# A change to a kernel

A Trainium2 kernel in Tile. Each change is traced through the code before it is run; then its result is given, and at the end why.

## The inputs

From the reference program:

~~~python
D_MODEL = 1024
BATCH = 1
SEQ = 1024
DEPTH = 1
CHUNK = 64
Q_BLOCK = 128
A_HEADS = 8
A_HEAD_DIM = 64
A_WIDTH = A_HEADS * A_HEAD_DIM
IDX_HEADS = 4
IDX_DIM = 64
TOPK_MAX = 256
REL_BUCKETS = 32
REL_MAX_DIST = 128
SSM_GROUPS = 16
SSM_GROUP_CH = 16
SSM_WIDTH = SSM_GROUPS * SSM_GROUP_CH
SSM_STATE = 64
DT_MIN = 0.001
DT_MAX = 0.1
MEM_TOKENS = 256
MEM_HEADS = 4
MEM_HEAD_DIM = 64
MEM_WIDTH = MEM_HEADS * MEM_HEAD_DIM
N_BRANCHES = 3
FFN_DIM = 2816
NORM_EPS = 1e-6
IN_SPLITS = (A_WIDTH, A_HEAD_DIM, A_HEAD_DIM, IDX_HEADS * IDX_DIM, IDX_DIM, IDX_HEADS,
             SSM_WIDTH, MEM_WIDTH, N_BRANCHES * D_MODEL)
W_IN_COLS = (A_WIDTH + 2 * A_HEAD_DIM + IDX_HEADS * IDX_DIM + IDX_DIM + IDX_HEADS
             + SSM_WIDTH + MEM_WIDTH + N_BRANCHES * D_MODEL)
kernel_name = 'hybrid_dsa_s5_memory_macaron_block'
~~~

The reference program's inputs, by name, type and shape:

~~~text
x: float32 [1, 1024, 1024]
mem: float32 [1, 256, 1024]
ffn1_norm: float32 [1, 1024]
ffn1_w_in: float32 [1, 1024, 5632]
ffn1_w_out: float32 [1, 2816, 1024]
mix_norm: float32 [1, 1024]
w_in: float32 [1, 1024, 4548]
a_q_gain: float32 [1, 64]
a_k_gain: float32 [1, 64]
rel_bias: float32 [32, 8]
w_o_a: float32 [1, 512, 1024]
ssm_lambda_re: float32 [1, 16, 64]
ssm_lambda_im: float32 [1, 16, 64]
ssm_log_dt: float32 [1, 16]
ssm_b_re: float32 [1, 16, 64, 16]
ssm_b_im: float32 [1, 16, 64, 16]
ssm_c_re: float32 [1, 16, 16, 64]
ssm_c_im: float32 [1, 16, 16, 64]
ssm_d: float32 [1, 256]
w_glu: float32 [1, 256, 2048]
mem_norm: float32 [1, 1024]
w_mem_kv: float32 [1, 1024, 512]
m_q_gain: float32 [1, 64]
m_k_gain: float32 [1, 64]
w_o_m: float32 [1, 256, 1024]
w_out: float32 [1, 1024, 1024]
ffn2_norm: float32 [1, 1024]
ffn2_w_in: float32 [1, 1024, 5632]
ffn2_w_out: float32 [1, 2816, 1024]
final_norm: float32 [1, 1024]
~~~

## The kernel

This version passes the check below. Parts that the changes do not touch are left out, as marked.

~~~python
from contextlib import ExitStack, contextmanager
import concourse.bass as bass
import concourse.tile as tile
from concourse import mybir
from concourse._compat import with_exitstack
F32 = mybir.dt.float32
F16 = mybir.dt.float16
BF = mybir.dt.bfloat16
I32 = mybir.dt.int32
AF = mybir.ActivationFunctionType
OP = mybir.AluOpType
AX = mybir.AxisListType
PSUM = bass.MemoryType.PSUM
DRAM = bass.MemoryType.DRAM
P = 128
S = 1024
D = 1024
ND = D // P
HT = 512
FFN = 2816
NF = FFN // P
# ... lines 22 to 26 left out
LOG2E = 1.4426950408889634
LN2_HI, LN2_LO = 0.693359375, -2.12194440054690581e-4
MAGIC = 12582912.0
EXP_C = (1.0 / 5040, 1.0 / 720, 1.0 / 120, 1.0 / 24, 1.0 / 6, 0.5, 1.0)
GELU_A, GELU_B = 0.044715, 0.7978845608028654
# ... lines 32 to 37 stand in the diff
           (244, 248, 8), (248, 249, 7), (249, 250, 6), (250, 251, 5), (251, 252, 4), (252, 253, 3),
           (253, 254, 2), (254, 255, 1), (255, 256, 0), (256, 257, 17), (257, 258, 18), (258, 259, 19),
           (259, 260, 20), (260, 261, 21), (261, 262, 22), (262, 263, 23), (263, 267, 24), (267, 271, 25),
           (271, 278, 26), (278, 287, 27), (287, 301, 28), (301, 319, 29), (319, 346, 30), (346, 384, 31)]
def sp(ap):
    return ap.rearrange("p (a t) -> p a t", a=2)
class Engine:
    def __init__(self, model, name, engine):
        self.model, self.name, self.engine = model, name, engine
# ... lines 47 to 54 left out
class Model:
    ENGINES = ("tensor", "vector", "scalar", "gpsimd", "sync")
    GRAIN = 2048
    def __init__(self, nc):
        self.nc = nc
        self.t = {n: 0.0 for n in self.ENGINES}
        self.dma, self.end = 0.0, 0.0
        self.wrote, self.used, self.last, self.slots, self.ring, self.free = {}, {}, {}, {}, {}, set()
        for n in self.ENGINES:
            setattr(self, n, Engine(self, n, getattr(nc, n)))
    def tile(self, t, bufs):
        ring = self.slots.setdefault(t.tensor.slot_key(), [])
        ring.append(t.tensor.name)
        if len(ring) > bufs:
            self.ring[t.tensor.name] = self.last.get(ring[-bufs - 1], 0.0)
        return t
    def grains(self, ap):
# ... lines 72 to 75 left out
        lo = (ap.offset % row if row else ap.offset) * size
        hi = lo + sum((c - 1) * st for st, c in list(ap.ap)[1:]) * size
# ... lines 78 to 89 left out
        sbuf = all(a.space == bass.MemoryType.SB for a in [out] + ins)
# ... lines 91 to 94 left out
    def count(self, e, op, aps, acc):
# ... lines 96 to 104 left out
        if op == "dma_start":
# ... lines 106 to 108 left out
            end, e = self.dma + 2.2, "dma"
        else:
            end = self.t[e] = at + self.cost(e, op, out, ins, acc is not None) + (0.093 if acc is not None and e == "scalar" else 0.0)
# ... lines 112 to 122 left out
class Sched:
    AHEAD = 3.0
    def __init__(self, model):
        self.model = model
        self.threads, self.ev, self.fired, self.stream = [], {}, [], None
# ... lines 128 to 132 left out
    def fire(self, name):
        self.fired.append(name)
# ... lines 135 to 143 left out
        m.end = self.t
# ... lines 145 to 174 left out
class Seg:
    def __init__(self, parts, nk, cols, rows=None, mul=1.0, base=None, k0=0):
        self.parts, self.nk, self.cols, self.rows, self.mul, self.base, self.k0 = parts, nk, cols, rows, mul, base, k0
        self.n = nk * cols
    def ready(self, t):
        return self.rows is None or self.rows.n >= self.k0 + self.nk and t >= self.rows.at[self.k0 + self.nk - 1]
    def cuts(self):
        n, m = (self.n, S) if self.rows is None else (self.nk, max(1, S // 2 // self.cols))
        return [(c, min(n, c + m)) for c in range(0, n, m)]
    def of_rows(self, a):
        return a[:, self.k0:self.k0 + self.nk]
class WBlock:
    def __init__(self, kb, segs, uses):
        self.kb, self.segs, self.uses, self.takes = kb, segs, uses, 1
        self.n = sum(g.n for g in segs)
        self.stage, self.at = 0, 0.0
        self.steps, self.mark = [(self.load, None)], {"load": 1}
        for g in segs:
            self.steps += [(self.square, g, c0, c1) for c0, c1 in g.cuts()]
        self.mark["square"] = self.first = len(self.steps)
        for i, g in enumerate(segs):
            if g.rows is not None:
                self.steps.append((self.weigh, g))
            self.steps.append((self.scale, g))
            self.mark["scale", i] = len(self.steps)
            self.steps += [(self.split, g, c0, c1) for c0, c1 in g.cuts()]
            self.mark["split", i] = len(self.steps)
        self.last = len(self.steps)
    def load(self, _):
        kb, nc = self.kb, self.kb.nc
# ... lines 205 to 213 left out
    def square(self, g, c0, c1):
        kb, nc = self.kb, self.kb.nc
        if c0 == 0:
            g.ss = kb.small.tile([P, 3], F32, name="wss", tag="wss", bufs=8)
# ... lines 218 to 231 left out
        kb, nc = self.kb, self.kb.nc
        j = kb.small.tile([P, g.nk], F32, name="wj", tag="wj", bufs=2)
        nc.vector.scalar_tensor_tensor(j, g.rq, 1.0, g.of_rows(g.rows.inv2), op0=OP.mult, op1=OP.mult,
                                       accum_out=g.ss[:, 0:1])
    def scale(self, g):
        kb, nc = self.kb, self.kb.nc
        t = kb.small.tile([P, 3], F32, name="wsc", tag="wsc", bufs=12)
        kb.cross_pow2(g.ss, g.nss, t)
        g.s, g.inv = t[:, 1:2], t[:, 2:3]
# ... lines 241 to 247 left out
        self.inv = self.segs[0].inv
    def split(self, g, c0, c1):
        kb, nc = self.kb, self.kb.nc
# ... lines 251 to 254 left out
        hl = self.parts[:, 2 * g.o:2 * g.o + 2 * n]
        h, l = hl[:, 0:n], hl[:, n:2 * n]
        g.hl = hl.rearrange("p (j k c) -> p j k c", j=2, k=g.nk)
# ... lines 258 to 265 left out
        self.hl = self.segs[0].hl
    def taking(self):
        f, *a = self.steps[self.stage]
        return f == self.split and a[0] is self.segs[0] and a[1] == 0
# ... lines 270 to 276 left out
    def go(self, mark=None):
        upto = self.last if mark is None else self.mark[mark]
        while self.stage < upto:
            self.step()
    def step(self):
        m = self.kb.nc
        f, *a = self.steps[self.stage]
        end, m.end = m.end, 0.0
        f(*a)
        self.stage += 1
        self.at, m.end = m.end, max(end, m.end if f == self.split else 0.0)
class Use:
    def __init__(self, uses):
        self.uses = uses
# ... lines 291 to 298 stand in the diff
        self.steps = [(self.load, None), (self.square, 0), (self.square, 1), (self.scale, 0), (self.split, 0, 0)]
        self.first, self.mark = 3, {"load": 1, "square": 3, "head": 5}
        self.steps += [(self.split, 0, 1), (self.split, 1, 0), (self.split, 1, 1)]
        self.last = len(self.steps)
    @property
    def uses(self):
        return sum(u.uses for u in self.use)
    def load(self, _):
        kb, nc = self.kb, self.kb.nc
        self.f = nc.tile(kb.wst.tile([P, 4 * self.HALF], F32, name="wf", tag="wf"), 2)
        for i, src in enumerate(self.src):
            o = self.f[:, 2 * i * self.HALF:2 * (i + 1) * self.HALF]
            nc.sync.dma_start(o.rearrange("p (k c) -> p k c", k=ND), src.rearrange("(k p) c -> p k c", p=P))
    def a(self, i):
        return self.f[:, i * self.HALF:(i + 1) * self.HALF]
    def can_sum(self, t):
        i, p = self.summed, self.prev
        if i > 1 or self.stage == 0 or self.kb.sums is None or t < self.load_at:
            return False
        return p is None or p.stage >= (6, 8)[i] and p.summed == 2
    def sum(self):
        kb, nc, i = self.kb, self.kb.nc, self.summed
        H = self.HALF
        end, nc.end = nc.end, 0.0
        self.s[i] = kb.sums.tile([P, 2 * H], F32, name="wsum", tag=f"wsum{i}")
        x, y = self.s[i][:, 0:H], self.s[i][:, H:2 * H]
        sub = lambda o, a, b: nc.gpsimd.tensor_tensor(o, a, b, op=OP.subtract)
        if i == 0:
            nc.gpsimd.tensor_tensor(x, self.a(2), self.a(3), op=OP.add)
            sub(y, x, self.a(0))
        else:
            sub(x, self.a(0), self.a(2))
            sub(y, self.a(1), self.s[0][:, H:2 * H])
        self.summed += 1
        self.sums_at[i], nc.end = nc.end, end
    def square(self, i):
        kb, nc = self.kb, self.kb.nc
        if i == 0:
            self.ss = kb.small.tile([P, 3], F32, name="wss", tag="wss", bufs=8)
        n = 2 * self.HALF
        nc.scalar.activation(kb.junk(n), self.f[:, i * n:(i + 1) * n], AF.Square, accum_out=self.ss[:, i:i + 1])
    def scale(self, _):
        kb, nc = self.kb, self.kb.nc
        t = kb.small.tile([P, 3], F32, name="wsc", tag="wsc", bufs=12)
        kb.cross_pow2(self.ss, 2, t)
        self.sc, self.inv = t[:, 1:2], t[:, 2:3]
        nc.vector.tensor_scalar(self.inv, t[:, 0:1], INV_MUL, self.base, op0=OP.mult, op1=OP.mult)
    def split(self, i, j):
# ... lines 347 to 355 stand in the diff
        if j == 1:
            while self.summed <= i:
                self.sum()
            c0, src = 2 * H if i == 0 else H, self.s[i]
        else:
            c0, src = 0, self.f[:, 0:2 * H] if i == 0 else self.a(3)
        h, l = (x[:, c0:c0 + src.shape[1]] for x in self.hl[i])
        nc.scalar.activation(h, src, AF.Copy, scale=self.sc)
        nc.vector.scalar_tensor_tensor(l, src, self.sc, h, op0=OP.mult, op1=OP.subtract)
    def form(self, name):
        i, j = self.FORMS[name]
# ... lines 367 to 378 stand in the diff
        return m.t["vector"] if self.steps[self.stage][0] == self.scale else max(m.t["scalar"], m.t["vector"])
    def step(self):
        f = self.steps[self.stage][0]
        WBlock.step(self)
        if f == self.load:
            self.load_at = self.at
class Stream:
    BACKLOG = 3.0
    def __init__(self, sched):
        self.sched, self.blocks, self.seen, self.pos, self.ring = sched, [], -1, {}, []
    def add(self, blocks):
        for b in blocks:
            self.pos[id(b)] = len(self.blocks)
            self.blocks.append(b)
    def begin(self, w, segs=None):
        i = self.pos[id(w)]
        if i > self.seen + 1:
            yield f"block{i - 1}"
        if i > self.seen:
            assert i == self.seen + 1
            self.seen = i
            self.sched.ev[f"block{i}"] = self.sched.t
        w.go(("split", segs - 1) if isinstance(segs, int) else segs)
    @staticmethod
    def end(w):
        w.uses -= 1
    def room(self):
        return len(self.ring) < 3 or self.ring[-3].uses == 0
    def take(self, user, n):
        assert self.room()
        self.ring.append(user)
        kb = self.kb
        return kb.nc.tile(kb.whl.tile([P, n], F16, name="wh", tag="wh"), 3)
    def prep(self):
        m = self.sched.model
        t = self.sched.t
        for j in range(max(self.seen, 0), min(self.seen + 4, len(self.blocks))):
# ... lines 416 to 419 left out
            while 0 < b.stage < b.last and b.can(t) and b.behind(m) < t + self.BACKLOG:
                if b.taking() and not (self.room() and (j == 0 or self.blocks[j - 1].takes == 0)):
                    break
                b.step()
# ... lines 424 to 431 stand in the diff
    def put(self, k, src, mul=None):
        self.late += [self.steps(k, src, mul)]
        self.more()
    def more(self):
        self.late = [g for g in self.late if next(g, 0) is None]
    def flush(self):
        while self.late:
            self.more()
# ... lines 440 to 446 stand in the diff
        inv = self.inv[:, k:k + 1]
        if mul is None:
            nc.vector.tensor_scalar(inv, t[:, 1:2], INV_MUL, None, op0=OP.mult)
        else:
            nc.vector.tensor_scalar(inv, t[:, 1:2], INV_MUL, mul, op0=OP.mult, op1=OP.mult)
        nc.vector.tensor_tensor(self.inv2[:, k:k + 1], inv, inv, op=OP.mult)
        nc.scalar.activation(hl[:, 0], src, AF.Copy, scale=t[:, 2:3])
        yield None
        nc.vector.scalar_tensor_tensor(hl[:, 1], src, t[:, 2:3], hl[:, 0], op0=OP.mult, op1=OP.subtract)
        self.n, self.at[k] = k + 1, nc.t["vector"] + 0.12
    def x(self, half):
        return lambda i, k: self.t[k][:, i, half * HT:(half + 1) * HT]
class Builder:
    def __init__(self, ctx, tc):
        self.ctx, self.tc, self.nc = ctx, tc, Model(tc.nc)
        en = ctx.enter_context
        self.const = en(tc.tile_pool(name="const", bufs=1))
        self.small = en(tc.tile_pool(name="small", bufs=2))
        self.wst = en(tc.tile_pool(name="wst", bufs=2))
        self.whl = en(tc.tile_pool(name="whl", bufs=3))
        self.tmp = en(tc.tile_pool(name="tmp", bufs=2))
        self.ps, self.rings = None, {}
# ... lines 469 to 475 stand in the diff
        self.ones_b = self.const.tile([P, P], BF, name="ones_b")
        nc.vector.memset(self.ones_b, 1.0)
        io = self.t2("io").bitcast(I32)[:, 0:P]
        nc.gpsimd.iota(io, pattern=[[1, P]], base=0, channel_multiplier=-1)
        self.ident = self.const.tile([P, P], F32, name="ident")
        nc.vector.tensor_scalar(self.ident, io, 0.0, None, op0=OP.is_equal)
        self.ident_b = self.const.tile([P, P], BF, name="ident_b")
        nc.vector.tensor_copy(self.ident_b, self.ident)
        self.ident_h = self.const.tile([P, P], F16, name="ident_h")
        nc.vector.tensor_copy(self.ident_h, self.ident)
        nc.scalar.activation(self.junk(1), self.ones[:, 0:1], AF.Square)
    def junk(self, n):
        return self.small.tile([P, S], F16, name="junk", tag="junk", bufs=1)[:, 0:n]
    def junk2(self, n):
        return self.small.tile([P, 256], F16, name="junk2", tag="junk2", bufs=1)[:, 0:n]
    @contextmanager
    def psum(self, name, mm, ms, lg=0, ao=0):
        with self.tc.tile_pool(name=name, bufs=1, space=PSUM) as self.ps:
            self.n_ps = {"mm": mm, "ms": ms, "lg": lg, "ao": ao}
            yield self.ps
    def bank(self, tag, dt=F32):
        n = self.n_ps[tag]
        t = self.nc.tile(self.ps.tile([P, 2048 // mybir.dt.size(dt)], dt, name=tag, tag=tag, bufs=n), n)
        self.rings[tag] = t.tensor.slot_key()
        return t
    def due(self, tag):
        ring, n = self.nc.slots.get(self.rings.get(tag), []), self.n_ps[tag]
        return self.nc.last.get(ring[-n], 0.0) if len(ring) >= n else 0.0
    def mm(self):
        return self.bank("mm")
    def ms(self):
        return self.bank("ms")
    def t2(self, name):
        return self.nc.tile(self.tmp.tile([P, HT], F32, name=name, tag="t2", bufs=4), 4)
# ... lines 510 to 520 left out
        for _ in range(3):
# ... lines 522 to 556 left out
    def load_gains(self, gains):
        nc = self.nc
        n = len(gains)
        rows = self.small.tile([n * ND, P], F32, name="grow", bufs=1)
# ... lines 561 to 567 left out
        ss = self.small.tile([P, n], F32, name="gss", bufs=1)
# ... lines 569 to 576 left out
        nc.vector.tensor_scalar(self.ginv, a, INV_MUL, None, op0=OP.mult)
        self.gs = self.const.tile([P, n, ND], F32, name="gs")
# ... lines 579 to 614 left out
            turn(0, k, ("lg", "mm", "ms")[k % 3], act if k % 2 else nc.vector.tensor_copy)
# ... lines 616 to 655 left out
    def norm_split(self, xa, half, sums, gi, name, xs=None):
# ... lines 657 to 659 left out
        yield from self.rstd_row(sums(), out)
        r = out[0]
        hv = self.hview(xa)
        hs = {}
        for k in range(ND + 1):
            if k < ND:
                hs[k] = self.t2("hs")
                nc.vector.scalar_tensor_tensor(sp(hs[k]), xa[:, k, :, half] if xs is None else sp(xs[k]), self.gs[:, gi, k:k + 1], sp(r),
                                               op0=OP.mult, op1=OP.mult)
            if k:
                o = hv[:, k - 1, :, half * HT:(half + 1) * HT]
                nc.scalar.activation(o[:, 0], hs[k - 1], AF.Copy)
                (nc.vector if k % 2 else nc.gpsimd).tensor_tensor(o[:, 1], hs.pop(k - 1), o[:, 0], op=OP.subtract)
                if k == 2:
                    soon = nc.end
                if k == ND:
                    self.sched.ev[f"h{name}.{half}"] = soon
                yield max(self.sched.t, nc.t["vector"] - 2.5) if half else None
    def norm_forms(self, xa, half, sums, gi, name, F):
        nc = self.nc
        yield f"x{name}.{half}"
        out = []
        yield from self.rstd_row(sums(), out)
# ... lines 683 to 742 stand in the diff
            nc.scalar.activation(sp(ss), x, AF.Square)
        else:
            sq = self.t2("sq")
            nc.scalar.activation(sp(sq), x, AF.Square)
            nc.vector.tensor_tensor(ss, ss, sq, op=OP.add)
    def matmul3(self, out, w, x, nk, swap=False, ks=None):
        nc = self.nc
        for k in range(nk) if ks is None else ks:
            for i, (a, b) in enumerate(((0, 0), (1, 0), (0, 1)) if swap else ((0, 0), (0, 1), (1, 0))):
                nc.tensor.matmul(out, w(a, k), x(b, k), start=k == 0 and i == 0, stop=k == nk - 1 and i == 2)
    @staticmethod
    def head_order(n):
        o = [(0, 0), (1, 0), (0, 1), (1, 1)]
        return o + [(i, h) for i in range(2, n) for h in range(2)]
    @staticmethod
    def tail_order(n, m):
# ... lines 759 to 767 stand in the diff
    def rows_block(self, w, rows, uses, cuts):
# ... lines 769 to 777 stand in the diff
        r0, r1 = chunks[-1]
        b.append([self.out_block(w, rows, 4, r0) if d == 0 else self.rows_block(w, rows, 4, [(r0, r1 - r0)])
                  for d, w in enumerate(cols)])
        order = []
        for (r0, r1), blocks in zip(chunks, b):
            order += a[max(r0 + 1, 0) if r0 else 0:min(r1 + 1, NF)] + blocks
        return a, b, order
    def ffn_in(self, name, pool, a, rows, xa, before=None):
        nc = self.nc
        hv = self.hview(xa)
        gt = {}
        for i, (f, half) in enumerate(self.head_order(NF)):
# ... lines 790 to 792 left out
            yield from self.stream.begin(w)
            g, u = self.mm(), self.bank("lg")
            for j, out in ((0, g), (1, u)):
                for k0 in range(0, ND, 4):
                    self.matmul3(out, lambda i, k: w.hl[:, i, k, j * P:(j + 1) * P],
# ... lines 798 to 806 left out
            si = self.t2("si")
# ... lines 808 to 813 left out
    def ffn_strassen(self, name, rows, a, b, F, ring, early, chunks, xd):
        nc = self.nc
        C = HT // 2
# ... lines 817 to 823 left out
        def begin(f, c, tiles, gt):
            w = a[f]
            yield from self.stream.begin(w, "head")
            v = lambda g, j: g.rearrange("p (h a t) -> p a h t", h=2, a=2)[:, j, c.start // C:c.stop // C]
            return dict(w=w, c=c, gt=[v(gt, j) for j in range(2)], **dict(zip(("a", "u2", "u3", "si"), tiles)))
# ... lines 829 to 833 left out
        def m1(s):
            s["b1"] = self.mm()
            product(s, "b1", "A11", "B11", False)
            nc.scalar.activation(s["a"], s["b1"][:, s["c"]], AF.Copy)
        def m2(s):
            product(s, "b1", "A12", "B21", True)
            nc.scalar.activation(s["si"], s["b1"][:, s["c"]], AF.Silu, scale=s["w"].inv)
        def body(s, with2, ev=lambda form: None):
            w = s["w"]
            w.go()
            yield ev("T2")
            s["b2"], s["b3"] = self.bank("lg"), self.bank("ao")
            product(s, "b2", "S2", "T2", False)
            add(s, "u2", "b2", "a")
            yield ev("T1")
            product(s, "b3", "S1", "T1", False)
            yield None
            if with2:
                m2(s)
                yield None
            if s["c"].stop == HT:
                w.use[0].uses -= 1
            yield ev("T3")
            product(s, "b2", "S3", "T3", True)
            add(s, "u3", "b2", "a")
            rows.more()
            yield ev("T4")
            s["b4"] = self.bank("lg")
            add(s, "a", "b3", "u3")
            product(s, "b4", "A22", "T4", False)
            add(s, "u3", "b4", "u3")
            out_half(s, 0, "u3", "si")
            yield ev("B22")
            product(s, "b3", "S4", "B22", True)
            if s["c"].stop == HT:
                w.use[1].uses -= 1
            add(s, "u2", "b3", "u2")
            nc.scalar.activation(s["u2"], s["u2"], AF.Silu, scale=w.inv)
            out_half(s, 1, "a", "u2")
            yield None
        def put(f, gt):
            rows.put(f, gt, a[f].inv)
            rows.flush()
        def out(blocks, r0, r1):
            xo = {}
            def x_in(i):
                if i < 2 * ND:
                    xo[i] = ring("xo")
                    nc.scalar.dma_start(xo[i], xd[i // 2, i % 2])
            x_in(0)
            for i in range(2 * ND):
                x_in(i + 1)
                w, c = blocks[i // 4], i // 2 % 2 * P
                yield from self.stream.begin(w)
                g, acc, x, t = w.segs[0], self.mm(), rows.x(i % 2), xo.pop(i)
                for k0 in range(0, g.nk, 4):
                    self.matmul3(acc, lambda j, k: g.hl[:, j, k, c:c + P], lambda j, k: x(j, r0 + k), g.nk,
                                 ks=range(k0, min(k0 + 4, g.nk)))
                    yield None
# ... lines 893 to 918 stand in the diff
            yield None
            yield from body(s, True)
            if f == chunks[n][1] and n < len(chunks) - 1:
                yield from out(b[n], *chunks[n])
                n += 1
            put(f, gt)
    def out_stage(self, blocks, rows, new_xo, xd_in, per, m, done, first=1, cut=(0, HT), between=None):
        nc = self.nc
        xo = {}
        order = [(d, half, slice(0, HT)) for d, half in self.tail_order(ND, m)]
        d, half, _ = order.pop()
        order += [(d, half, slice(c0, c1)) for c0, c1 in zip(cut, cut[1:])]
        def x_in(i):
            if i < len(order) and order[i][:2] not in xo:
                t = xo[order[i][:2]] = new_xo()
                nc.scalar.dma_start(t, xd_in[order[i][:2]])
        accs = {}
        def begun(n, d, half, s):
            w = blocks[d // per]
            c = (d % per) * P
            yield from self.stream.begin(w, 1)
            acc, x, t = self.mm()[:, s], rows.x(half), xo[d, half][:, s]
# ... lines 941 to 952 left out
        def ended(n, more):
# ... lines 954 to 965 left out
            end, x, t = self.bank("lg")[:, s], rows.x(half), xo[d, half][:, s]
            g1 = w.segs[1]
# ... lines 968 to 981 left out
    def keep_x(self, name, xa, ss, xd_out):
        nc = self.nc
        def done(d, half, _, acc, w, xo):
            nc.vector.scalar_tensor_tensor(xa[:, d, :, half], sp(acc), w.inv, sp(xo), op0=OP.mult, op1=OP.add)
            nc.sync.dma_start(sp(xd_out[d, half]), xa[:, d, :, half])
            self.square_add(ss[half], xa[:, d, :, half], d == 0)
            if d == ND - 1:
                self.sched.fire(f"x{name}.{half}")
            yield None
        return done
    def bias_strip(self, rel_bias, pool):
# ... lines 993 to 1006 left out
        for lo, hi, b in BUCKETS:
# ... lines 1008 to 1012 left out
        up = pool.tile([P, 8, 256], F32, name="rup")
        nc.sync.dma_start(up, bass.AP(tensor=br.tensor, offset=br.offset, ap=[[1, P], [384, 8], [1, 256]]))
# ... lines 1015 to 1030 left out
    def key_parts(self, pool, k, n, out, scale=None):
# ... lines 1032 to 1041 left out
        for j in range(2):
# ... lines 1043 to 1046 left out
            src = pt[:, 0:n * P]
            if len(o.shape) > 2:
                src = src.rearrange("p (i h n) -> p i h n", i=2, h=n // 2)
            nc.scalar.activation(o, src, AF.Copy)
            yield None
    def mem_kv(self, pool, mem, w):
# ... lines 1053 to 1057 left out
        ss = self.small.tile([P, 2], F32, name="mss", bufs=1)
# ... lines 1059 to 1111 left out
    def s5_load(self, pool, lam_re, lam_im, log_dt, b_re, b_im, c_re, c_im, d):
        nc = self.nc
        NQ, C = 8, 16
        tile_ = lambda n, sh: pool.tile(sh, F32, name="p" + n)
        rows, ldt, d_t = tile_("rows", [16, P]), tile_("ldt", [8, 2]), tile_("d", [16, 16])
# ... lines 1117 to 1127 left out
    def s5_params(self, pool):
        nc = self.nc
        NQ, L, C = 8, 8, 16
# ... lines 1131 to 1137 left out
        rows, ldt, bs, cs_in, d_t = self.s5_in
# ... lines 1139 to 1176 left out
        nc.scalar.activation(cth, th, AF.Sin, scale=0.5)
# ... lines 1178 to 1243 left out
        for kk in range(L):
# ... lines 1245 to 1344 left out
        for half in range(2):
# ... lines 1346 to 1424 left out
        hi, lo, e = tile_("hi"), tile_("lo"), tile_("e")
# ... lines 1426 to 1449 left out
        nc.vector.tensor_scalar(e, hi, 32768.0, 2.0, op0=OP.is_ge, op1=OP.mult)
        nc.vector.scalar_tensor_tensor(lo, lo, -1.0, e, op0=OP.add, op1=OP.add)
        nc.vector.tensor_scalar(e, lo, 0.0, None, op0=OP.is_lt)
        nc.vector.scalar_tensor_tensor(e, lo, 65536.0, e, op0=OP.is_ge, op1=OP.subtract)
        nc.vector.tensor_tensor(hi, hi, e, op=OP.add)
# ... lines 1455 to 1609 left out
        for half in range(2):
# ... lines 1611 to 1629 left out
        for half in range(2):
# ... lines 1631 to 1695 left out
        st = {}
# ... lines 1697 to 1736 left out
    def attention(self, strip, xf, qT, kT, v):
# ... lines 1738 to 1743 left out
        st, zs, done, todo = {}, {}, [], []
# ... lines 1745 to 1796 left out
        def turn(i):
# ... lines 1798 to 1801 left out
            cols = []
# ... lines 1803 to 1827 left out
    def in_turn(self, n, logits, exps, turn, mix, out, need=None):
        t = self.nc.t
        end, turned, mixed = {}, {}, {}
# ... lines 1831 to 1851 left out
    def mixer_blocks(self, w_in, w_glu, w_o_a, w_o_m, w_out, gi):
        base = self.ginv[:, gi:gi + 1]
# ... lines 1854 to 1869 left out
    def mixer(self, w, xa, ss, xd_in, xd_out, after):
        nc, tc, sched = self.nc, self.tc, self.sched
        hv = self.hview(xa)
        en = ExitStack()
        mx = self.mx = en.enter_context(tc.tile_pool(name="mx", bufs=1))
# ... lines 1875 to 1892 left out
        def side():
            with tc.tile_pool(name="ix", bufs=1) as pool:
# ... lines 1895 to 1901 left out
            with tc.tile_pool(name="ma", bufs=1) as pool:
                yield from self.mem_attention(pool, qmS)
            with tc.tile_pool(name="s5", bufs=1) as pool:
                yield from self.s5_side(pool, w["y"])
            self.at = yx.enter_context(tc.tile_pool(name="at", bufs=1)).tile([P, 12 * HT], F32, name="at")
# ... lines 1907 to 1916 left out
        def gate(b, c, j, d):
# ... lines 1918 to 1951 left out
        room = lambda i, n: xf[:, i * HT:(i + n) * HT].rearrange("p (j t) -> p j t", j=n)
# ... lines 1953 to 1956 left out
        self.stream.BACKLOG = 3
        g_in(0)
        g_in(1)
        late = []
        for n in range(2 * ND):
# ... lines 1962 to 1966 left out
            gb, ga = self.bank("lg"), self.mm()
# ... lines 1968 to 1990 left out
            self.matmul3(po, lambda i, k: wa.hl[:, i, k, c:c + P], heads(qS, half), 4, ks=range(2, 4))
            self.stream.end(b)
            if half == 0:
                mt[d] = room(9 + 2 * (d % 3), 2)
            def rest(d=d, half=half, wa=wa, po=po, ta=ta, sb=sb):
                m = mt[d][:, half]
                nc.scalar.activation(m, po, AF.Copy, scale=wa.inv)
                nc.vector.scalar_tensor_tensor(m, ta, 1.0, m, op0=OP.add, op1=OP.mult)
                nc.gpsimd.tensor_tensor(m, m, sb, op=OP.add)
                if half == 1:
                    w["m"].put(d, mt[d].rearrange("p h t -> p (h t)"))
            late.append(rest)
            yield None
        w["out"][0].go(("split", 0))
        late.pop()()
        self.stream.BACKLOG = 3
        nc.free.add(xa.tensor.name)
        en.close()
        xo, F = after()
        xo = iter([xo[i % len(xo)] for i in range(2 * ND)])
        for h in range(2):
# ... lines 2012 to 2020 stand in the diff
                turn(*late.pop())
        def turn(d, half, c, xn):
            n = (c.stop - c.start) // P
            t0 = (half * HT + c.start) // P
            pt = self.bank("lg")
# ... lines 2026 to 2032 left out
            nc.vector.tensor_tensor(xt[:, t0:t0 + n, d * P:(d + 1) * P], pt[:, 0:n * P].rearrange("p (i n) -> p i n", i=n),
                                    gb[:, None, d * P:(d + 1) * P].to_broadcast([P, n, P]), op=OP.mult)
            if d == ND - 2:
                sums[half] = self.vss[:, 4 * half:4 * half + 4]
                nc.vector.tensor_scalar(sums[half], self.row_sums(ss[half]), 1.0 / D, EPS, op0=OP.mult, op1=OP.add)
            if d == ND - 1:
                i0 = c.start // P
                nc.vector.scalar_tensor_tensor(v, v, 1.0 / D, sums[half][:, i0:i0 + n], op0=OP.mult, op1=OP.add)
# ... lines 2041 to 2048 left out
        def done(d, half, c, acc, w, xo):
            xn = self.t2("xn")
            nc.vector.scalar_tensor_tensor(xn[:, c], acc, w.inv, xo, op0=OP.mult, op1=OP.add)
            if d < ND - 1:
                self.square_add(ss[half], sp(xn), d == 0)
            late.append((d, half, c, xn))
            yield None
        return done, between
@with_exitstack
def tile_hybrid_block(ctx, tc, x, mem, ffn1_norm, ffn1_w_in, ffn1_w_out, mix_norm, w_in, a_q_gain, a_k_gain, rel_bias,
# ... lines 2059 to 2061 left out
    ctx.enter_context(tc.manual_schedule())
    kb = Builder(ctx, tc)
    nc, const, sched, stream = kb.nc, kb.const, kb.sched, kb.stream
    ctx.enter_context(kb.psum("ps", 2, 3, 2, 1))
    xa = const.tile([P, ND, 2, 2, HT // 2], F32, name="xa")
    nc.free.add(xa.tensor.name)
    ss = [const.tile([P, HT], F32, name=f"ss{h}") for h in range(2)]
    xd = [kb.dram.tile([ND, 2, P, HT], F32, name=f"xd{i}") for i in range(3)]
    for n in ("vs", "mvs"):
        setattr(kb, n, const.tile([P, 3], F32, name=n))
    for n in ("kss", "vss"):
# ... lines 2073 to 2080 stand in the diff
    stream.add(a1 + b1 + order + order2)
    st, ld = ExitStack(), ExitStack()
    pa = st.enter_context(tc.tile_pool(name="g1", bufs=1))
    g1.pool = pa
    lp = ld.enter_context(tc.tile_pool(name="ld", bufs=1))
    xt = [lp.tile([P, D], F32, name="xt", tag="xt", bufs=S // P) for i in range(S // P)]
    x_in = lambda e, i: e.dma_start(xt[i], x[0, i * P:(i + 1) * P])
# ... lines 2088 to 2096 left out
    def setup():
        xs = [pa.tile([P, 2, HT], F32, name="xs", tag=f"G{i}") for i in range(10, 2, -1)]
        xs = [[xs[4 * h + k // 2][:, k % 2] for k in range(ND)] for h in range(2)]
        v = [kb.small.tile([P, 4], F32, name="xv", tag="xv", bufs=2) for _ in range(2)]
        norm = [kb.norm_split(xa, h, lambda h=h: v[h], 0, "1", xs[h]) for h in range(2)]
        sched.add(norm[1], 0)
        yield from kb.load_x(xs, xd[0], xt, v, gains, norm[0])
        ld.close()
        kb.gga, kb.ca = kb.head_gains(a_q_gain, a_k_gain, "ga")
        kb.ggm, kb.cm = kb.head_gains(m_q_gain, m_k_gain, "gm")
        with tc.tile_pool(name="si", bufs=1) as pool:
            kb.s5_load(pool, ssm_lambda_re[0], ssm_lambda_im[0], ssm_log_dt[0], ssm_b_re[0], ssm_b_im[0], ssm_c_re[0],
                       ssm_c_im[0], ssm_d[0])
            with tc.tile_pool(name="sv", bufs=1) as pool:
                yield from kb.mem_kv(pool, mem[0], w_mem_kv[0])
            with tc.tile_pool(name="su", bufs=1) as pool:
                yield from kb.bias_strip(rel_bias, pool)
            with tc.tile_pool(name="sw", bufs=1) as pool:
                yield from kb.s5_params(pool)
        sched.fire("setup")
        yield None
    def before(f):
        if f == 12 and g1.pool is pa:
            yield "setup"
            g1.pool = st.enter_context(tc.tile_pool(name="g2", bufs=1))
    def main():
        yield from kb.ffn_in("1", pa, a1, g1, xa, before)
        for h in range(2):
            sched.add(kb.norm_split(xa, h, lambda h=h: kb.row_sums(ss[h]), 1, "2"), 0)
        xo = lambda: pa.tile([P, 2, HT], F32, name="xo", tag="gt", bufs=2)[:, 0]
        yield from kb.out_stage(b1, g1, xo, xd[0], 1, 2, kb.keep_x("2", xa, ss, xd[1]))
        st.close()
        with ExitStack() as en:
# ... lines 2130 to 2162 stand in the diff
    sched.run()
_INS = ["x", "mem", "ffn1_norm", "ffn1_w_in", "ffn1_w_out", "mix_norm", "w_in", "a_q_gain", "a_k_gain", "rel_bias",
        "w_o_a", "ssm_lambda_re", "ssm_lambda_im", "ssm_log_dt", "ssm_b_re", "ssm_b_im", "ssm_c_re", "ssm_c_im",
        "ssm_d", "w_glu", "mem_norm", "w_mem_kv", "m_q_gain", "m_k_gain", "w_o_m", "w_out", "ffn2_norm",
        "ffn2_w_in", "ffn2_w_out", "final_norm"]
_OUTS = [((1, S, D), "float32")]
def kernel(**inputs):
    import numpy as _np
    import concourse.bacc as _bacc
# ... lines 2172 to 2178 stand in the diff
        arrays[f"in_{name}_dram"] = a
        args.append(nc.dram_tensor(f"in_{name}_dram", a.shape, _mybir.dt.from_np(a.dtype), kind="ExternalInput").ap())
    for i, (shape, dtype) in enumerate(_OUTS):
        dt = _mybir.dt.from_np(_np.dtype(dtype))
        args.append(nc.dram_tensor(f"out_{i}_dram", shape, dt, kind="ExternalOutput").ap())
# ... lines 2184 to 2186 left out
    got = tuple(r.results[0][f"out_{i}_dram"] for i in range(len(_OUTS)))
    return got[0]
~~~

## The check

Each version is built for the chip and then run in the instruction-level simulator with its race detector on. The run must end, and the outputs must be finite and agree with the reference within bounds. A version can fail by a data race, a semaphore race, a deadlock, NaN or inf, wrong values, a read of memory that it has not written, or a refusal by the build. The simulator fills memory that was never written with NaN and refuses most reads of bytes that still belong to an earlier tile. Tile gives a tile its slot at its first write; tiles of one tag take their slots in the order in which the code first writes them, while other ready work may be reordered; a deadlock over slots is found when the kernel is built. The race detector takes semaphore waits and drains, with what follows from them, as order. Queue order serves between TensorE's matmuls and transposes, except in the row-tile case below; on another engine it does not order a compute instruction's write after an earlier compute instruction's read, whatever the distance. It also counts as data races, when nothing orders them, two engines on one PSUM bank and 32-partition quadrant, reads included; two matmuls from different row tiles of one tiling mode into one bank and quadrant; and two Pool instructions in which different Q7 cores both read or both write the same 16 partitions, the cores being counted from each operand's start partition. A wait on an engine's compute instruction covers its earlier compute instructions. Most reads of SBUF or PSUM bytes last written under another tensor's name are refused, padding included.

## Change 1, to the kernel above

~~~diff
--- before.py
+++ after.py
@@ -32,6 +32,7 @@
 LAG = 0.8
 TOPK, TOPK_ORDER = 256, (2, 3, 4, 5, 7, 6)
 TOPK_ACT, TOPK_DVE = ((7, 6, 5),), (2, 3, 4)
+PLAIN = 2
 ATT_ORDER = (0, 1, 2, 3, 4, 5, 6, 7)
 UNSEEN, NEG, UNDER, P_SCALE = -1e30, -(2.0 ** 100), -3e38, 1024.0
 BUCKETS = [(165, 192, 14), (192, 210, 13), (210, 224, 12), (224, 233, 11), (233, 240, 10), (240, 244, 9),
@@ -291,8 +292,8 @@
 class SBlock(WBlock):
     HALF = ND // 2 * P
     FORMS = {"A11": (0, 0), "A12": (0, 1), "S1": (0, 2), "S2": (0, 3), "A22": (1, 0), "S3": (1, 1), "S4": (1, 2)}
-    def __init__(self, kb, gate, up, base, extra=None):
-        self.kb, self.src, self.base, self.extra, self.takes = kb, (gate, up), base, extra, 1 if extra else 2
+    def __init__(self, kb, gate, up, base):
+        self.kb, self.src, self.base, self.takes = kb, (gate, up), base, 2
         self.use, self.hl, self.prev = [Use(1), Use(1)], [None, None], None
         self.stage, self.at, self.load_at = 0, 0.0, 0.0
         self.summed, self.sums_at, self.s = 0, [0.0, 0.0], [None, None]
@@ -347,9 +348,7 @@
         kb, nc = self.kb, self.kb.nc
         H = self.HALF
         n = (4, 3)[i] * H
-        if j == 0 and i == 1 and self.extra:
-            self.hl[i] = self.extra(n)
-        elif j == 0:
+        if j == 0:
             hl = kb.stream.take(self.use[i], 2 * n)
             self.hl[i] = hl[:, 0:n], hl[:, n:2 * n]
             self.takes -= 1
@@ -367,12 +366,10 @@
         return lambda q, k: self.hl[i][q][:, j * self.HALF + k * P:j * self.HALF + (k + 1) * P]
     def taking(self):
         f, *a = self.steps[self.stage]
-        return f == self.split and a[1] == 0 and not (a[0] and self.extra)
+        return f == self.split and a[1] == 0
     def can(self, t):
         f, *a = self.steps[self.stage]
         if f == self.split and a[1] and (self.summed <= a[0] or t < self.sums_at[a[0]]):
-            return False
-        if f == self.split and a[0] and self.extra and self.kb.late_room is None:
             return False
         return t >= self.at and (f != self.scale or t >= self.kb.due("ms"))
     def behind(self, m):
@@ -424,8 +421,9 @@
             while isinstance(b, SBlock) and b.can_sum(t) and m.t["gpsimd"] < t + self.BACKLOG:
                 b.sum()
 class Rows:
-    def __init__(self, kb, nk, tag, pool=None, slot=None):
-        self.kb, self.nk, self.tag, self.pool, self.t, self.slot = kb, nk, tag, pool, {}, slot or (lambda k: k)
+    def __init__(self, kb, nk, tag, pool=None, room=None):
+        self.kb, self.nk, self.tag, self.pool, self.t = kb, nk, tag, pool, {}
+        self.room = room or (lambda k: self.pool.tile([P, 2, S], F16, name=tag, tag=f"{tag}{k}"))
         self.inv = kb.const.tile([P, nk], F32, name=tag + "i")
         self.inv2 = kb.const.tile([P, nk], F32, name=tag + "j")
         self.n, self.at, self.late = 0, {}, []
@@ -440,7 +438,7 @@
     def steps(self, k, src, mul):
         kb, nc = self.kb, self.kb.nc
         t = kb.small.tile([P, 3], F32, name="rsc", tag="rsc", bufs=4)
-        hl = self.t[k] = self.pool.tile([P, 2, S], F16, name=self.tag, tag=f"{self.tag}{self.slot(k)}")
+        hl = self.t[k] = self.room(k)
         nc.scalar.activation(kb.junk(S), src, AF.Square, accum_out=t[:, 0:1])
         yield None
         kb.pow2(t[:, 0:1], t[:, 1:2], t[:, 2:3])
@@ -469,7 +467,7 @@
         self.dram = en(tc.tile_pool(name="dram", bufs=1, space=DRAM))
         self.sched = Sched(self.nc)
         self.stream = self.sched.stream = Stream(self.sched)
-        self.stream.kb, self.sums, self.late_room = self, None, None
+        self.stream.kb, self.sums = self, None
         nc = self.nc
         self.ones = self.const.tile([P, P], F32, name="ones")
         nc.vector.memset(self.ones, 1.0)
@@ -683,60 +681,46 @@
         r = out[0]
         K, C = ND // 2, HT // 2
         X = lambda i, j, k=slice(0, K): xa[:, i * K + k.start:i * K + k.stop, j, half]
-        def norm(k):
-            x = xa[:, k, :, half]
-            nc.vector.scalar_tensor_tensor(x, x, self.gs[:, gi, k:k + 1], sp(r), op0=OP.mult, op1=OP.mult)
         def parts(form, x, k=slice(0, K)):
-            hi, lo = (F[form][:, k, j, half * C:(half + 1) * C] for j in range(2))
+            hi, lo = (F["B12", half][:, k, j] if form == "B12" else F[form][:, k, j, half * C:(half + 1) * C]
+                      for j in range(2))
             nc.scalar.activation(hi, x, AF.Copy)
-            return lambda: nc.vector.tensor_tensor(lo, x, hi, op=OP.subtract)
-        def done(form):
-            self.sched.ev[f"f{name}.{half}.{form}"] = nc.t["vector"]
-        def pace():
-            return max(self.sched.t, nc.t["vector"] - 2.5) if half else None
+            return lambda e: e.tensor_tensor(lo, x, hi, op=OP.subtract)
+        def pace(d=2.5):
+            return max(self.sched.t, nc.t["vector"] - d)
+        late, soon = [], None
+        for k in range(0, ND, 2):
+            for q in (k, k + 1):
+                x = xa[:, q, :, half]
+                nc.vector.scalar_tensor_tensor(x, x, self.gs[:, gi, q:q + 1], sp(r), op0=OP.mult, op1=OP.mult)
+            i, kk = k // K, slice(k % K, k % K + 2)
+            los = [parts(f"B{i + 1}{j + 1}", X(i, j, kk), kk) for j in range(2)]
+            los[0](nc.vector)
+            los[1](nc.gpsimd)
+            soon = soon or nc.end
+            yield pace() if half else None
+        self.sched.ev[f"h{name}.{half}"] = soon
+        yield "forms"
         sub = lambda e, o, x, y: e.tensor_tensor(o, x, y, op=OP.subtract)
-        for i, form in enumerate(("B11", "B21")):
-            for k in range(K):
-                norm(i * K + k)
-            lo = parts(form, X(i, 0))
-            if i == 0:
-                yield pace()
-                lo()
-                done(form)
-                sub(nc.vector, X(0, 0), X(0, 1), X(0, 0))
-                continue
-            yield pace()
-            t2 = []
-            for k in (slice(0, 2), slice(2, 4)):
-                t = self.t2("hs").rearrange("p (k t) -> p k t", k=2)
-                sub(nc.vector, t, X(1, 1, k), X(0, 0, k))
-                t2.append((k, t))
-            lo()
-            done(form)
-            yield pace()
+        sub(nc.vector, X(0, 0), X(0, 1), X(0, 0))
         sub(nc.gpsimd, X(0, 1), X(1, 1), X(0, 1))
-        los = [parts("T2", t, k) for k, t in t2]
-        hi1 = parts("T1", X(0, 0))
-        for lo in los:
-            lo()
-        for k, t in t2:
-            sub(nc.gpsimd, X(1, 0, k), X(1, 0, k), t)
-        done("T2")
-        yield pace()
-        hi3 = parts("T3", X(0, 1))
-        hi1()
-        done("T1")
-        yield pace()
-        hi22 = parts("B22", X(1, 1))
-        hi4 = parts("T4", X(1, 0))
-        hi3()
-        done("T3")
-        yield pace()
-        hi4()
-        done("T4")
-        yield pace()
-        hi22()
-        done("B22")
+        yield pace(0.5)
+        lo = parts("T1", X(0, 0))
+        sub(nc.vector, X(1, 1), X(1, 1), X(0, 0))
+        yield pace(0.5)
+        lo(nc.vector)
+        lo = parts("T2", X(1, 1))
+        yield pace(0.5)
+        lo(nc.vector)
+        sub(nc.vector, X(1, 0), X(1, 0), X(1, 1))
+        yield pace(0.5)
+        lo = parts("T3", X(0, 1))
+        lo(nc.gpsimd)
+        yield pace(0.5)
+        lo = parts("T4", X(1, 0))
+        yield pace(0.5)
+        lo(nc.vector)
+        self.sched.ev[f"f{name}.{half}"] = self.sched.t
     def square_add(self, ss, x, first):
         nc = self.nc
         if first:
@@ -759,9 +743,10 @@
         o = [(i, h) for i in range(n - m) for h in range(2)]
         return o + [(i, h) for h in range(2) for i in range(n - m, n)]
     def ffn_blocks(self, w_in, w_out, gi, rows):
-        a = [WBlock(self, [Seg([(0, w_in[:, f * P:(f + 1) * P]), (P, w_in[:, FFN + f * P:FFN + (f + 1) * P])], ND, 2 * P,
-                               base=self.ginv[:, gi:gi + 1])], 2) for f in range(NF)]
+        a = [self.in_block((w_in[:, f * P:(f + 1) * P], w_in[:, FFN + f * P:FFN + (f + 1) * P]), gi) for f in range(NF)]
         return a, [self.out_block(w_out[:, d * P:(d + 1) * P], rows, 2) for d in range(ND)]
+    def in_block(self, cols, gi):
+        return WBlock(self, [Seg([(0, cols[0]), (P, cols[1])], ND, 2 * P, base=self.ginv[:, gi:gi + 1])], 2)
     def out_block(self, w, rows, uses, first=0):
         n = rows.nk - 2
         return self.rows_block(w, rows, uses, ((first, n - first), (n, 2)))
@@ -769,9 +754,10 @@
         return WBlock(self, [Seg([(0, w[k0 * P:(k0 + nk) * P])], nk, w.shape[1], rows, mul=0.5, k0=k0)
                              for k0, nk in cuts], uses)
     def sblocks(self, w_in, w_out, gi, rows, chunks):
-        a = [SBlock(self, w_in[:, f * P:(f + 1) * P], w_in[:, FFN + f * P:FFN + (f + 1) * P], self.ginv[:, gi:gi + 1],
-                    (lambda n: self.late_room(n)) if f == 1 else None) for f in range(NF)]
-        for p, q in zip(a, a[1:]):
+        cols = lambda f: (w_in[:, f * P:(f + 1) * P], w_in[:, FFN + f * P:FFN + (f + 1) * P])
+        a = [self.in_block(cols(f), gi) if f < PLAIN else SBlock(self, *cols(f), self.ginv[:, gi:gi + 1])
+             for f in range(NF)]
+        for p, q in zip(a[PLAIN:], a[PLAIN + 1:]):
             q.prev = p
         cols = [w_out[:, 2 * d * P:2 * (d + 1) * P] for d in range(ND // 2)]
         b = [[self.rows_block(w, rows, 4, [(r0, r1 - r0)]) for w in cols] for r0, r1 in chunks[:-1]]
@@ -893,26 +879,36 @@
                 self.stream.end(w)
                 nc.vector.scalar_tensor_tensor(t, acc, g.inv, t, op0=OP.mult, op1=OP.add)
                 nc.sync.dma_start(xd[i // 2, i % 2], t)
-        tiles = [early(f) for f in range(2)]
-        for half in range(2):
-            ev = lambda form: f"f{name}.{half}.{form}"
-            c = slice(half * C, (half + 1) * C)
-            st = []
-            for f in range(2):
-                if f == 0:
-                    yield ev("B11")
-                st.append((yield from begin(f, c, *tiles[f])))
-                m1(st[f])
-                yield None
-            for f in range(2):
-                yield ev("B21") if f == 0 else None
-                m2(st[f])
-            for f in range(2):
-                yield from body(st[f], False, ev)
-        for f in range(2):
-            put(f, tiles[f][1])
+        gts = [early(f) for f in range(PLAIN)]
+        for i, (f, half) in enumerate(self.head_order(PLAIN)):
+            if i in (0, 2):
+                yield f"h{name}.{half}"
+            w = a[f]
+            yield from self.stream.begin(w)
+            if i == 2:
+                self.sums = F["pool"]
+            if i == 3:
+                self.sched.fire("forms")
+            banks = self.mm(), self.bank("lg")
+            for j in range(2):
+                for bank, c in zip(banks, (0, P)):
+                    x = lambda q, k: (F["B12", half][:, k % 4, q] if (j, k // 4) == (1, 0) else
+                                      F[f"B{k // 4 + 1}{j + 1}"][:, k % 4, q, half * C:(half + 1) * C])
+                    self.matmul3(bank[:, j * C:(j + 1) * C], lambda p, k: w.hl[:, p, k, c:c + P], x, ND)
+                    yield None
+            self.stream.end(w)
+            si = self.t2("si")
+            nc.scalar.activation(si, banks[0], AF.Silu, scale=w.inv)
+            nc.vector.scalar_tensor_tensor(gts[f][:, half * HT:(half + 1) * HT], banks[1], w.inv, si, op0=OP.mult, op1=OP.mult)
+            yield None
+            if half == 1:
+                rows.put(f, gts[f])
+                rows.flush()
         n = 0
-        for f in range(2, NF):
+        for f in range(PLAIN, NF):
+            if f == PLAIN:
+                for half in range(2):
+                    yield f"f{name}.{half}"
             gt = ring("gt")
             s = yield from begin(f, whole, [ring("post") for _ in range(4)], gt)
             m1(s)
@@ -2012,9 +2008,8 @@
             sched.add(self.norm_forms(xa, h, lambda h=h: self.row_sums(ss[h]), 2, "3", F), 0)
         yield from self.out_stage(w["out"], w["m"], lambda: next(xo), xd_in, 2, 4, self.keep_x("3", xa, ss, xd_out), 4)
         m3.close()
-    def final(self, xa, ss, gb, out):
-        nc = self.nc
-        xt = xa.rearrange("p k a h t -> p (k a h t)").rearrange("p (i n) -> p i n", i=S // P)
+    def final(self, xt, ss, gb, out):
+        nc = self.nc
         late, sums = [], {}
         def between():
             if late:
@@ -2073,8 +2068,8 @@
         setattr(kb, n, const.tile([P, 8], F32, name=n))
     kb.wi = const.tile([P, 2, 8, 4], F32, name="wi")
     kb.ginv = const.tile([P, 5], F32, name="ginv")
-    chunks = [(0, 8), (8, 15), (15, 22)]
-    g1, g2 = Rows(kb, NF, "G"), Rows(kb, NF, "H", slot=lambda k: k - max(r0 for r0, _ in chunks if r0 <= k))
+    chunks = [(0, 11), (11, 22)]
+    g1, g2 = Rows(kb, NF, "G"), Rows(kb, NF, "H")
     a1, b1 = kb.ffn_blocks(ffn1_w_in[0], ffn1_w_out[0], 0, g1)
     a2, b2, order2 = kb.sblocks(ffn2_w_in[0], ffn2_w_out[0], 2, g2, chunks)
     mw, order = kb.mixer_blocks(w_in[0], w_glu[0], w_o_a[0], w_o_m[0], w_out[0], 1)
@@ -2130,33 +2125,42 @@
             F = {}
             def after():
                 pool = en.enter_context(tc.tile_pool(name="g3", bufs=1, reuse_waits="tile"))
-                kb.sums = pool
-                for n in ("B11", "B21", "T2", "T1", "T3", "T4", "B22"):
-                    F[n] = pool.tile([P, ND // 2, 2, HT], F16, name="F" + n)
-                return [pool.tile([P, HT], F32, name="xo3", tag=f"xo3{i}") for i in range(5)], F
+                F["pool"], F["B12", 0] = pool, pool.tile([P, ND // 2, 2, HT // 2], F16, name="FB12", tag="wsum1")
+                names = ("B11", "B21", "B22", "T1", "T2", "T3", "T4")
+                F["all"] = pool.tile([P, len(names), ND // 2, 2, HT], F16, name="F")
+                for i, n in enumerate(names):
+                    F[n] = F["all"][:, i]
+                F["xo"] = [pool.tile([P, HT], F32, name="xo3", tag=f"xo3{i}") for i in range(4)]
+                return F["xo"], F
             yield from kb.mixer(mw, xa, ss, xd[1], xd[2], after)
             nc.free.discard(xa.tensor.name)
-            pool = g2.pool = en.enter_context(tc.tile_pool(name="g4", bufs=1, reuse_waits="tile"))
+            pool = en.enter_context(tc.tile_pool(name="g4", bufs=1, reuse_waits="tile"))
+            F["B12", 1] = pool.tile([P, ND // 2, 2, HT // 2], F16, name="FB12", tag="H7")
             tiles = xa.rearrange("p k a h t -> p (k a h t)").rearrange("p (i t) -> p i t", t=HT)
             n = {"post": 0, "gt": 0, "xo": 0}
             def ring(kind):
                 n[kind] += 1
                 i = n[kind] - 1
+                if kind == "xo":
+                    return F["xo"][i % 4]
                 if kind == "gt":
                     i = 8 + 2 * (i % 2)
                     return tiles[:, i:i + 2].rearrange("p i t -> p (i t)")
-                return tiles[:, i % 8 if kind == "post" else 12 + i % 4]
-            spare = lambda i: pool.tile([P, 2 * HT], F32, name="early", tag=f"H{i}")
-            kb.late_room = lambda n: tuple(spare(i).bitcast(F16)[:, 0:n] for i in (2, 3))
-            def early(f):
-                t = spare(6 + f)
-                return [t[:, i * HT // 2:(i + 1) * HT // 2] for i in range(4)], spare(4 + f)
+                return tiles[:, i % 8]
+            def room(k):
+                k %= chunks[0][1]
+                if k > 8:
+                    i = 12 + 2 * (k - 9)
+                    return tiles[:, i:i + 2].rearrange("p i t -> p (i t)").bitcast(F16).rearrange("p (j t) -> p j t", j=2)
+                return pool.tile([P, 2, S], F16, name="H", tag=f"H{k}")
+            g2.room = room
+            early = lambda f: pool.tile([P, 2 * HT], F32, name="early", tag=f"H{5 + f}")
             yield from kb.ffn_strassen("3", g2, a2, b2, F, ring, early, chunks, xd[2])
-            gb = pool.tile([P, 2, HT], F32, name="gb", tag="H7").rearrange("p h t -> p (h t)")
+            gb = tiles[:, 8:10].rearrange("p i t -> p (i t)")
             nc.scalar.dma_start(gb, final_norm.to_broadcast([P, D]))
-            xo = lambda: kb.t2("xo")
-            done, between = kb.final(xa, ss, gb, out[0])
-            yield from kb.out_stage(b2[-1], g2, xo, xd[2], 2, 1, done, cut=(0, HT // 2, HT), between=between)
+            xt = F["all"].rearrange("p n k j t -> p (n k j t)").bitcast(F32)[:, 0:S * D // P].rearrange("p (i n) -> p i n", n=D)
+            done, between = kb.final(xt, ss, gb, out[0])
+            yield from kb.out_stage(b2[-1], g2, lambda: ring("xo"), xd[2], 2, 2, done, cut=(0, HT // 2, HT), between=between)
             between()
     sched.add(setup(), 1)
     sched.add(main(), 3)
@@ -2172,7 +2176,7 @@
     import concourse.tile as _tile
     from concourse import mybir as _mybir
     from concourse.bass_utils import run_bass_kernel_spmd as _run
-    nc = _bacc.Bacc("TRN2", target_bir_lowering=False, num_devices=1, dynamic_dma_scratch_size=8192)
+    nc = _bacc.Bacc("TRN2", target_bir_lowering=False, num_devices=1, dynamic_dma_scratch_size=4096)
     arrays, args = {}, []
     for name in _INS:
         a = _np.ascontiguousarray(inputs[name])
~~~

### Trace

1. Hunks in order.
   - `PLAIN = 2` is added.
   - `SBlock` loses `extra`, so it always takes two `wh` slots.
   - `Rows` gets `room` in place of `slot`.
   - `late_room` goes.
   - `norm_forms` is rewritten: B forms first, then an event wait, then T forms.
   - `in_block` is split out, and `sblocks` makes blocks 0 and 1 plain `WBlock`s.
   - `ffn_strassen` runs f = 0, 1 as plain matmuls.
   - `final` takes `xt` from outside.
   - Chunks become (0,11), (11,22).
   - `after` makes one tensor `F`, a `FB12` under tag `wsum1`, and 4 `xo3` tiles instead of 5.
   - Pool g4 gets `FB12` under `H7`, `room`, early tiles under H5 and H6, and `gb` in `xa`.
   - The last stage has m = 2, and DMA scratch is 4096.

2. `SBlock` takes. Ring entries at block a[2] are …, a0, a1. Head split: `ring[-3]` is the last mixer output block, finished by then. Split (1,0) in `w.go()` tests a0, whose two `stream.end(w)` calls came at i = 0 and i = 2, so `uses == 0`. The head of f = 3 tests a1, ended at i = 1 and i = 3. The assertion holds, and each `wh` tile is written right after `take`.

3. Can a block sum before `sums` is set? `can_sum` refuses `sums is None`. `body` reaches `w.go()` only for f ≥ 2, after `self.sums = F["pool"]` at i == 2. Closed.

4. `FB12` half 0 shares `wsum1`. Bytes: 4·2·256·2 = 4096. `wsum` is [P, 1024] F32 = 4096. The matmuls that read `F["B12", 0]` are those of half 0, trips i = 0 and i = 1. `sums` is set at i == 2, after both are traced, so the `wsum1` tile follows every reader. Closed.

5. `norm_forms` algebra. X00 becomes B12 − B11 = T1. X01 becomes B22 − B12 = T3. X11 becomes B22 − T1 = T2. X10 becomes B21 − T2 = T4. The removed code made the same four. The gpsimd write of X01 follows the vector read of X01, and the vector write of X11 follows the gpsimd read of X11; both are dependencies on `xa`, which the framework tracks. The four B copies are made before these overwrites. `lo(nc.gpsimd)` has SBUF operands only, which is legal.

6. Indices of the B copies. At k = 0, kk = 0:2 of i = 0; at k = 4, kk = 0:2 of i = 1; at k = 6, kk = 2:4 of i = 1. `F["B12", half][:, k, j]` is [P, 2, 256], as is X. All eight k of B11, B12, B21 and B22 are covered.

7. Events. `h3.half` is set only after the k loop, so the readers are traced after the writers. "forms" is fired at i == 3, before that trip's matmuls. Does the norm thread then overwrite what they read? It writes T1..T4 and `xa`, while the matmuls read B forms only. Main waits on `h3.1` at i == 2, and half 1 sets it before it yields "forms"; no cycle. `f3.0` and `f3.1` are set after T4 and awaited at f == 2. `body` now gets the default `ev`, giving None, after both halves are complete.

8. Is `F["B12", 1]` present when half 1 asks for it? It is created after `kb.mixer` returns, while `x3.1` fires in the last `done`. Between them main has the end of `out_stage` and `m3.close()`; the norm thread has `rstd_row`. The yields inside `rstd_row` and the scheduler's choice are left out, so this stays open as a host-side ordering risk.

9. Plain matmuls. For token part j, k = 0..7: k // 4 picks the row block, and `(1, 0)` goes to B12. The columns `bank[:, j*C:(j+1)*C]` hold one finished group before the other starts in that bank. The Trainium skill's PSUM page says `first_mm` clears bits, not data, over the whole bank. The j = 0 group is complete by then, so its sums survive. Each matmul has 256 columns, below 512.

10. Scaling. Gate: `scale=w.inv`. Up: `banks[1]` times `w.inv` times `si`. So `rows.put(f, gts[f])` without `mul` is right, where the Strassen path passes `a[f].inv`. The layout half·512 + j·256 + t matches "p (h a t)". Each gts tile is wholly written before its put.

11. Chunks. The order is a[0:12] + b0, then a[12:22] + b1. In `ffn_strassen`, f = 11 runs its body, then `out(b[0], 0, 11)`, then put(11). `room(11)` gives k = 0, tag H0, after the readers of row 0. Rows 9 and 10 use `tiles[:, 12:14]` and `14:16`; rows 20 and 21 reuse them after `out`. `post` uses 0..7, `gt` 8..11. Nothing overlaps.

12. Tag reuse in g4. H5 and H6 hold early tiles, read by put(0) and put(1), then rows 5 and 6. H7 holds `FB12`, last read at i = 3, then row 7. All are 4096 bytes and first written in that order.

13. Weight sizes. A chunk block has 11·256 = 2816 elements, equal to FFN1's 22·128 = 2816, so `wf` and `wh` do not grow. `cuts` gives 2 rows of 256 = 512 a step. The last d = 0 block gets cuts (11, 9), (20, 2), which cover 11..21.

14. Space. g3: the F forms stay at 7·8192; `xo3` falls by 2048. g4 goes from 8 to 9 tags, +4096. Scratch falls by 4096. The net is −2048 bytes, so there is no overflow if the old version fitted. Whether gpsimd DMAs need more than 4096 bytes of scratch is not printed.

15. `xo3` with 4 tiles. The mixer's last stage is called with `first` = 4 and formerly rotated five. If four outputs are begun and a fifth x is prefetched before output 0 is ended, the new DMA would overwrite a live tile, giving wrong values. The loop deciding this is among the left-out lines of `out_stage`. In `out`, `x_in(i + 1)` keeps two live, so four are enough there. The mixer case remains a named risk.

16. Final stage. `xt` needs 8192 F32 columns, and `F["all"]` gives 7·4·2·512/2 = 14336. Rows 20 and 21 remain in `xa` during the last stage, and `xt` no longer lies there. `gb` takes tiles 8:10, the gt of f = 20, after its put. The writes over F follow the last product's reads through one tensor. With m = 2 the tail is (6,0), (7,0), (6,1), (7,1), so each half's squares up to d = 6 exist before its `sums`.

17. Weighing. All printed paths close. The riskiest new access is the `wsum1` sharing, closed by `self.sums = F["pool"]` at i == 2. Open are the mixer's four `xo3` tiles, the creation time of `F["B12", 1]` and the smaller scratch, none shown to fail by a printed line. The forecast is a pass, with wrong values from the `xo3` rotation as the main alternative.

Verdict before the run: it passes the check (chance of passing: 66 in 100).

### Result

The version passed the check. It also gave the right result on a Trainium2 chip.

## Why change 1 passed

A near version read memory that it had not written, or went out of bounds:

~~~text
RuntimeError: Attempt to read data for sbuf tensor F_15406 (id: 1498) accessed memory that's potentially conflicting with
  - wk5_6480 (line 1875, id: 777)
~~~

From that version to this one:

~~~diff
--- before.py
+++ after.py
@@ -721,4 +721,5 @@
         yield pace(0.5)
         lo(nc.vector)
+        self.sched.ev[f"f{name}.{half}"] = self.sched.t
     def square_add(self, ss, x, first):
         nc = self.nc
@@ -890,13 +891,9 @@
                 self.sched.fire("forms")
             banks = self.mm(), self.bank("lg")
-            for k in range(ND):
+            for j in range(2):
                 for bank, c in zip(banks, (0, P)):
-                    for n, (p, q) in enumerate(((0, 0), (0, 1), (1, 0))):
-                        for j in range(2):
-                            form, kk = f"B{k // 4 + 1}{j + 1}", k % 4
-                            x = F["B12", half][:, kk, q] if form == "B12" else F[form][:, kk, q, half * C:(half + 1) * C]
-                            nc.tensor.matmul(bank[:, j * C:(j + 1) * C], w.hl[:, p, k, c:c + P], x, start=k == n == j == 0,
-                                             stop=k == ND - 1 and n == 2, skip_group_check=True)
-                if k % 2:
+                    x = lambda q, k: (F["B12", half][:, k % 4, q] if (j, k // 4) == (1, 0) else
+                                      F[f"B{k // 4 + 1}{j + 1}"][:, k % 4, q, half * C:(half + 1) * C])
+                    self.matmul3(bank[:, j * C:(j + 1) * C], lambda p, k: w.hl[:, p, k, c:c + P], x, ND)
                     yield None
             self.stream.end(w)
@@ -910,4 +907,7 @@
         n = 0
         for f in range(PLAIN, NF):
+            if f == PLAIN:
+                for half in range(2):
+                    yield f"f{name}.{half}"
             gt = ring("gt")
             s = yield from begin(f, whole, [ring("post") for _ in range(4)], gt)
@@ -2161,5 +2161,5 @@
             xt = F["all"].rearrange("p n k j t -> p (n k j t)").bitcast(F32)[:, 0:S * D // P].rearrange("p (i n) -> p i n", n=D)
             done, between = kb.final(xt, ss, gb, out[0])
-            yield from kb.out_stage(b2[-1], g2, lambda: ring("xo"), xd[2], 2, 1, done, cut=(0, HT // 2, HT), between=between)
+            yield from kb.out_stage(b2[-1], g2, lambda: ring("xo"), xd[2], 2, 2, done, cut=(0, HT // 2, HT), between=between)
             between()
     sched.add(setup(), 1)
~~~

The weak point is the handover of the T forms from `norm_forms` to the Strassen blocks. Both halves stop at `yield "forms"`, which main fires only at `i == 3`. They then write T1 to T4 over several `pace(0.5)` yields, while main goes on to f = 2. There `body` first asks for "T2", and its default `ev` waits for nothing. The version that passes sets `self.sched.ev[f"f{name}.{half}"]` after the last T4 part, and main yields on `f3.0` and `f3.1` when `f == PLAIN`, so every form is written before a Strassen product is issued.

The near version lacks both the event and the wait. Its message reports a read of `F_15406` on bytes that still conflict with `wk5_6480`, an earlier tensor. That fits a product reading a T slice of `F["all"]` before its first write; the exact form is likely, since the message does not name it. The B forms are guarded by `h3.half` in both versions. The interleaved matmuls and the last stage's m = 1 also differ, but neither adds or removes a wait between the T writes and the Strassen reads. No run isolates these edits. The deciding rule, that most reads of bytes that still belong to an earlier tile are refused, comes from the message and the check.

The trace in hindsight. The forecast was right. Step 7 decided it: "`f3.0` and `f3.1` are set after T4 and awaited at f == 2" is the guard that the near version lacks. The recount agrees: 4096 bytes for `FB12`, 2816 elements per chunk block, 14336 F32 columns in `F["all"]`, and a net of −2048 bytes. Step 17 ranks the `wsum1` sharing as riskiest, though the near run points to the wait of step 7. Steps 8, 14 and 15 left doubts resting on unprinted lines: when `F["B12", 1]` is created, the 4096-byte scratch, and the rotation of four `xo3` tiles. The pass settles all three for this version.

To carry over. When one traced thread writes parts of a shared tensor and another reads them, check that the reader yields on an event set after the last part is written; where waits inside a body are dropped, look for the one that replaces them.
